# A change to a kernel

A Trainium2 kernel in Tile for eight cores. Each change is traced through the code before it is run; then its result is given, and at the end why.

## The inputs

From the reference program:

~~~python
D_MODEL = 1024
BATCH = 1
SEQ = 256
DEPTH = 2
D_MIX = D_MODEL
D_MLSTM = D_MIX // 2
D_SB = D_MIX - D_MLSTM
H_MLSTM = 4
DH_MLSTM = D_MLSTM // H_MLSTM
H_SB = 8
DH_SB = D_SB // H_SB
CONV_K = 4
MLSTM_CHUNK = 64
SB_BLOCK = 128
P_IN = 4 * D_MLSTM + 2 * H_MLSTM + 3 * D_SB
D_FF_DENSE = 2752
N_EXPERTS = 8
TOP_K = 2
D_FF_EXPERT = 3584
N_DENSE_LAYERS = (DEPTH + 1) // 2
N_MOE_LAYERS = DEPTH // 2
EPS = 1e-6
M_INIT = -1e30
kernel_name = 'hybrid_mlstm_stickbreak_moe'
_drawn_inputs = setup_float32
def setup_float32(seed: int = 0) -> dict:
    key = jax.random.key(0)
    ks = jax.random.split(key, 20)
    f32 = jnp.float32
    nrm = lambda k, shape, fan_in: jax.random.normal(k, shape, f32) * (fan_in ** -0.5)
    return {
        'x': jax.random.normal(ks[0], (BATCH, SEQ, D_MODEL), f32),
        'norm_mix_g': 1.0 + 0.02 * jax.random.normal(ks[1], (DEPTH, D_MODEL), f32),
        'w_in': nrm(ks[2], (DEPTH, D_MODEL, P_IN), D_MODEL),
        'b_igate': 0.1 * jax.random.normal(ks[3], (DEPTH, H_MLSTM), f32),
        'b_fgate': 3.0 + 3.0 * jax.random.uniform(ks[4], (DEPTH, H_MLSTM), f32),
        'conv_w': nrm(ks[5], (DEPTH, CONV_K, 2 * D_MLSTM), CONV_K),
        'conv_b': 0.02 * jax.random.normal(ks[6], (DEPTH, 2 * D_MLSTM), f32),
        'g_mlstm': 1.0 + 0.02 * jax.random.normal(ks[7], (DEPTH, D_MLSTM), f32),
        'g_sb': 1.0 + 0.02 * jax.random.normal(ks[8], (DEPTH, D_SB), f32),
        'w_out': nrm(ks[9], (DEPTH, D_MIX, D_MODEL), D_MIX),
        'norm_ffn_g': 1.0 + 0.02 * jax.random.normal(ks[10], (DEPTH, D_MODEL), f32),
        'ffn_w_gate': nrm(ks[11], (N_DENSE_LAYERS, D_MODEL, D_FF_DENSE), D_MODEL),
        'ffn_w_up': nrm(ks[12], (N_DENSE_LAYERS, D_MODEL, D_FF_DENSE), D_MODEL),
        'ffn_w_down': nrm(ks[13], (N_DENSE_LAYERS, D_FF_DENSE, D_MODEL), D_FF_DENSE),
        'w_router': nrm(ks[14], (N_MOE_LAYERS, D_MODEL, N_EXPERTS), D_MODEL),
        'moe_w_gate': nrm(ks[15], (N_MOE_LAYERS, N_EXPERTS, D_MODEL, D_FF_EXPERT), D_MODEL),
        'moe_w_up': nrm(ks[16], (N_MOE_LAYERS, N_EXPERTS, D_MODEL, D_FF_EXPERT), D_MODEL),
        'moe_w_down': nrm(ks[17], (N_MOE_LAYERS, N_EXPERTS, D_FF_EXPERT, D_MODEL), D_FF_EXPERT),
        'norm_final_g': 1.0 + 0.02 * jax.random.normal(ks[18], (D_MODEL,), f32),
    }
def setup_float32(seed=0):
    import zlib
    import numpy as np
    out = dict(_drawn_inputs(seed))
    spreads = {}
    factors = {'b_igate': 38.205,
     'conv_b': 3.439,
     'g_mlstm': 2.902,
     'norm_final_g': 8.381,
     'g_sb': 3.972,
     'norm_ffn_g': 3.289}
    for name, (base, spread) in spreads.items():
        noise = np.random.default_rng([zlib.crc32(name.encode()), seed]).standard_normal(out[name].shape)
        drawn = base * np.exp(spread * noise) if base else spread * noise
        out[name] = __import__('jax').numpy.asarray(drawn.astype(out[name].dtype))
    for name, factor in factors.items():
        out[name] = (out[name] * factor).astype(out[name].dtype)
    return out
def setup_inputs():
    return {k: jnp.asarray(v).astype(jnp.bfloat16) for k, v in setup_float32(0).items()}
~~~

## The kernel

This version passes the check below. Parts that the changes do not touch are left out, as marked.

~~~python
import math
from concourse import bass, mybir
from concourse.masks import make_identity
from concourse.kernels.custom_comms.mesh import tile_mesh_allgather_device, tile_mesh_alltoall_device
G = [list(range(8))]
C3 = ("core_a", "core_b", "hbm")
AF = mybir.ActivationFunctionType
ALU = mybir.AluOpType
BF = mybir.dt.bfloat16
F32 = mybir.dt.float32
EPS = 1e-6
SILU = "silu_and_others"
LNEXP = "natural_log_exp_and_others"
NEG = -1e30
WARM = 12
NW = 704
FFT = [(0, 128), (128, 128), (256, 88)]
SLOTS = 128
def input_shard_spec():
    return {
        "w_out": (None, None, C3),
        "ffn_w_gate": (None, None, C3),
        "ffn_w_up": (None, None, C3),
        "ffn_w_down": (None, C3, None),
        "moe_w_gate": (None, C3, None, None),
        "moe_w_up": (None, C3, None, None),
        "moe_w_down": (None, C3, None, None),
    }
def kernel(tc, ins, outs):
    nc = tc.nc
    V, S, PE, GP = nc.vector, nc.scalar, nc.tensor, nc.gpsimd
# ... lines 32 to 37 left out
    P, W, PSP = [p.__enter__() for p in pools]
    def ps(shape=(128, 512), dt=F32, tag="ps", bufs=4):
        return PSP.tile(list(shape), dt, name="ps", tag=tag, bufs=bufs)
    cnt = [0]
    def wt(shape, dt, name, bufs=1):
        return W.tile(list(shape), dt, name=name, tag=name, bufs=bufs)
    def allgather(o, i, pat="R p f -> S p R f"):
        tile_mesh_allgather_device(tc, o, i, pat, replica_groups=G)
    def gather2(*items):
        with tc.collective(replica_groups=G, shared_outs=[o[:] for o, _, _ in items], sems=len(items)) as cc:
            for sem, (o, i, pat) in zip(cc.sems, items):
                cc.remote_dma_broadcast_einops(o[:], i[:], remote_sem=sem, repeat=pat)
            for sem, (o, i, pat) in zip(cc.sems, items):
                cc.wait_inc(sem, 16, acquire=[o[:]])
    def gate(d, g, why="pace"):
        tc.add_manual_dep(
            d.ins, g.ins.name, mybir.DependencyInfo(mybir.DependencyClass.Sync, mybir.DependencyReason.DATA), reason=why
        )
    epsc = P.tile([128, 1], F32, name="epsc")
    V.memset(epsc[:], EPS)
    lneps = P.tile([128, 1], F32, name="lneps")
    V.memset(lneps[:], math.log(EPS))
    def rsq(o, i, eps=True):
        if eps:
            S.activation(o, i, AF.Ln, bias=epsc[0 : o.shape[0], :])
        else:
            S.activation(o, i, AF.Ln)
        return S.activation(o, o, AF.Exp, scale=-0.5)
    def tt(o, a, b, op):
        V.tensor_tensor(o, a, b, op)
    spid = nc.sync.partition_id()
    vpid = nc.vector.partition_id()
    iden = P.tile([128, 128], BF, name="iden")
    make_identity(nc, iden[:])
    blk = [None] * 14
    NB = 4
    NEXT = [0]
    def load_part3(b, w, after=None):
        c = slice(512 * (b % 7), 512 * (b % 7) + 512)
        if w < 2:
            t = P.tile([128, 8, 512], BF, name="mg", tag=("mg", "mu")[w], bufs=NB)
            src = ins[("moe_w_gate", "moe_w_up")[w]][0, 0, :, c].rearrange("(k p) n -> p k n", p=128)
        else:
            t = P.tile([128, 4, 1024], BF, name="md", tag="md", bufs=NB)
            src = ins["moe_w_down"][0, 0, c, :].rearrange("(k p) n -> p k n", p=128)
        h = t.shape[1] // 2
        for a in (0, h):
            d = nc.sync.dma_start(out=t[:, a : a + h], in_=src[:, a : a + h])
            if after is not None:
                gate(d, after)
        if w == 0:
            blk[b] = []
        blk[b].append(t)
    def load_next(n, after=None):
        for _ in range(n):
            load_part3(*divmod(NEXT[0], 3), after)
            NEXT[0] += 1
    L0cm = tc.sbuf_pool(name="l0", bufs=1, side="right")
    L0 = L0cm.__enter__()
    def load_win(wi, l, eng, pid, after=None, part=None):
        w = ins["w_in"]
        def col(off, n):
            return w[l, :, bass.ds(off, n)].rearrange("(k p) n -> p k n", p=128)
        m = pid // 2
        def one(dst, off, n):
            d = eng.dma_start(out=wi[:, :, dst : dst + n], in_=col(off, n))
            if after is not None:
                gate(d, after)
        if part != 1:
            one(448, pid * 64 + 2056, 64)
            one(512, pid * 64 + 2568, 64)
            d = eng.dma_start(out=ifg[:, l], in_=w[l, :, 2048:2056].rearrange("(k p) n -> p k n", p=128))
            if after is not None:
                gate(d, after)
# ... lines 112 to 120 left out
    ifg = P.tile([128, 2, 8, 8], BF, name="ifg")
    xt = L0.tile([128, 2, 1024], BF, name="xt", tag="xt")
    for t in range(2):
        nc.sync.dma_start(out=xt[:, t, :], in_=ins["x"][0, t * 128 : (t + 1) * 128, :])
    NROW = 24
    rows = L0.tile([NROW, 128], BF, name="rows")
    GP.memset(rows[:], 0.0)
    smallb = P.tile([128, 16], BF, name="smallb")
    small = P.tile([128, NROW + 16], F32, name="small")
    rowb = P.tile([1, 2, 2, 128], BF, name="rowb")
    V.memset(smallb[:], 0.0)
    nrow = [0]
    def rload(src, n, w=128, o=0):
        c = nrow[0]
        nrow[0] += n
        nc.sync.dma_start(out=rows[c : c + n, o : o + w], in_=src)
        return c
    rows0 = L0.tile([8, 128], BF, name="rows0")
    nc.sync.dma_start(out=rows0[:], in_=ins["norm_mix_g"][0, :].rearrange("(k p) -> k p", p=128))
    wi0 = L0.tile([128, 8, NW], BF, name="wi0")
    wi1 = P.tile([128, 8, NW], BF, name="wi1")
# ... lines 142 to 144 left out
    load_win(wi0, 0, nc.sync, spid, part=0)
# ... lines 146 to 155 left out
    load_win(wi0, 0, nc.sync, spid, part=1)
# ... lines 157 to 162 left out
    def load_gfb(after):
        gfb = M.tile([128, 256], BF, name="gfb")
        for q in range(4):
            d = nc.sync.dma_start(
                out=gfb[32 * q : 32 * q + 32, :],
                in_=ins["norm_final_g"][256 * q : 256 * q + 256].rearrange("(o f) -> o f", o=1).to_broadcast([32, 256]),
            )
            gate(d, after)
        return gfb
    def load_wout(l, pool, after=None):
        t = pool.tile([128, 8, 128], BF, name=f"wo{l}")
        for h in range(2):
            d = nc.sync.dma_start(
                out=t[64 - 64 * h : 128 - 64 * h],
                in_=ins["w_out"][l, 512 * h : 512 * h + 512, :].rearrange("(r p) n -> p r n", p=64),
            )
            if after is not None:
                gate(d, after)
        return t
    wo = [load_wout(0, L0), None]
    fg = L0.tile([128, 8, 344], BF, name="fg")
    fu = L0.tile([128, 8, 344], BF, name="fu")
    fd = L0.tile([128, 3, 1024], BF, name="fd")
# ... lines 186 to 190 left out
    def tri(name, dt, fill_in, fill_out, pat, cm, op):
        t = P.tile([128, 128], dt, name=name)
        GP.memset(t[:], fill_in)
        GP.affine_select(out=t[:], in_=t[:], compare_op=op, fill=fill_out, base=0, pattern=[[pat, 128]], channel_multiplier=cm)
        return t
# ... lines 196 to 198 left out
    neg1 = P.tile([128, 128], F32, name="neg1")
    V.memset(neg1[:], -1.0)
    onef = P.tile([128, 128], F32, name="onef")
    V.memset(onef[:], 1.0)
    zerof = P.tile([64, 256], F32, name="zerof")
    V.memset(zerof[:], 0.0)
    inv1k = P.tile([128, 128], F32, name="inv1k")
    V.memset(inv1k[:], 1.0 / 1024)
    oneb = P.tile([128, 256], BF, name="oneb")
    V.memset(oneb[:], 1.0)
    mean_s = P.tile([64, 128], BF, name="mean_s")
    V.memset(mean_s[:, 0:64], 1.0 / 64)
    V.memset(mean_s[:, 64:128], 0.0)
    mean_m = P.tile([128, 128], BF, name="mean_m")
    V.memset(mean_m[:, 0:64], 0.0)
    V.memset(mean_m[:, 64:128], 1.0 / 128)
    half1 = P.tile([1, 128], BF, name="half1")
    V.memset(half1[:, 0:64], 0.0)
    V.memset(half1[:, 64:128], 1.0)
    epsh = P.tile([128, 1], F32, name="epsh")
    V.memset(epsh[0:64], EPS)
    V.memset(epsh[64:128], 0.0)
    lno = P.tile([128, 256], F32, name="lno")
    V.memset(lno[0:64], 0.0)
    tri_pos = iota_i = selb = sel17 = fsum = None
    def late_constants():
        nonlocal tri_pos, iota_i, selb, sel17, fsum
        tri_pos = tri("tri_pos", BF, 1.0, 0.0, 1, -1, ALU.is_gt)
        iota_i = P.tile([128, 128], F32, name="iota_i")
        GP.iota(iota_i[:], pattern=[[1, 128]], base=0, channel_multiplier=0, allow_small_or_imprecise_dtypes=True)
        selm = P.tile([128, 32], F32, name="selm")
        V.tensor_reduce(selm[:, 0:16], iden[:].rearrange("p (r j) -> p j r", j=16), mybir.AxisListType.X, ALU.add)
        V.memset(selm[:, 16:32], 0.0)
        selb = P.tile([128, 2, 32], BF, name="selb")
        V.memset(selb[:], 0.0)
        for t in range(2):
            V.tensor_copy(selb[:, t, 16 * t : 16 * t + 16], selm[:, 0:16])
        sel17 = P.tile([128, 17], F32, name="sel17")
        V.tensor_copy(sel17[:, 0:16], selm[:, 0:16])
        V.tensor_copy(sel17[:, 16:17], selm[:, bass.ds(vpid, 1)])
        fsum = P.tile([128, 128], F32, name="fsum")
        for a in range(4):
            for b in range(4):
                V.tensor_scalar(
                    fsum[32 * a : 32 * a + 32, 32 * b : 32 * b + 32], iden[32 * a : 32 * a + 32, 32 * a : 32 * a + 32],
                    1.0 / 1024, None, ALU.mult,
                )
    def gate_cols(l, wi):
        for j, c in enumerate((576, 608)):
            V.tensor_copy(wi[:, :, c : c + 1], ifg[:, l, :, bass.ds(vpid // 2 + 4 * j, 1)])
    def sc(c, p0=0, p1=128):
        return small[p0:p1, c : c + 1]
    g0 = P.tile([128, 8], F32, name="g0")
    pt = ps((128, 256), BF)
    PE.transpose(pt[:, 0:8], rows0[:], iden[0:8, 0:8])
    V.tensor_copy(g0[:], pt[:, 0:8])
    ss = wt([128, 2], F32, "ss")
    rstd_t = wt([128, 2], F32, "rstd_t", 2)
    rstd_b = wt([128, 256], F32, "rstd_b", 2)
    sqx = L0.tile([128, 1024], BF, name="sqx", tag="act")
    xg = L0.tile([128, 8, 256], BF, name="xg", tag="xg")
    S.activation(sqx[:], xt[:, 0, :], AF.Square, accum_out=ss[:, 0:1])
    for k in range(8):
        pt = ps((128, 256), BF)
        for t in range(2):
            PE.transpose(pt[:, 128 * t : 128 * t + 128], xt[:, t, 128 * k : 128 * k + 128], iden[:])
        if k == 3:
            S.activation(sqx[:], xt[:, 1, :], AF.Square, accum_out=ss[:, 1:2])
        if k in (2, 4, 6):
            S.activation(xg[:, k, :], pt[:], AF.Copy, scale=g0[:, k : k + 1])
        else:
            V.tensor_scalar(xg[:, k, :], pt[:], g0[:, k : k + 1], None, ALU.mult)
    S.activation(rstd_t[:], ss[:], AF.Ln, scale=1.0 / 1024, bias=epsc[:])
    S.activation(rstd_t[:], rstd_t[:], AF.Exp, scale=-0.5)
    pb = ps()
    for t in range(2):
        dg = wt([128, 128], F32, "dg", 2)
        V.tensor_scalar(dg[:], iden[:], rstd_t[:, t : t + 1], None, ALU.mult)
        PE.matmul(pb[:, 128 * t : 128 * t + 128], lhsT=onef[:, 0:128], rhs=dg[:], start=True, stop=True)
    V.tensor_copy(rstd_b[:], pb[:, 0:256])
    gate_cols(0, wi0)
    def small_columns():
        pt = ps((128, 256), BF)
        PE.transpose(pt[:, 0:NROW], rows[:], iden[0:NROW, 0:NROW])
        V.tensor_copy(small[:, 0:NROW], pt[:, 0:NROW])
        V.tensor_copy(small[:, NROW : NROW + 16], smallb[:])
    cdiag = [[[None] * 4 for _ in range(2)] for _ in range(2)]
    cds = [L0.tile([128, 8, 128], BF, name="cd0"), P.tile([128, 8, 128], BF, name="cd1")]
    def conv_diag(l, eng):
        for j in range(2):
            for t in range(4):
                eng.tensor_scalar(cds[l][:, j * 4 + t, :], iden[:], sc(c_cw[l][j] + t), None, ALU.mult)
                cdiag[l][j][t] = cds[l][:, j * 4 + t, :]
    xo = L0.tile([128, 2, 128], BF, name="xo")
    V.tensor_copy(xo[:], xt[:, :, bass.ds(vpid * 128, 128)])
    hT = wt([128, 256], F32, "hT", 2)
    pt = ps((128, 256), BF)
    for t in range(2):
        PE.transpose(pt[:, 128 * t : 128 * t + 128], xo[:, t, :], iden[:])
    V.tensor_copy(hT[:], pt[:])
    rw = P.tile([128, 16], F32, name="rw")
    rwq = P.tile([128, 16], BF, name="rwq")
    def order(inst, after):
        tc.add_manual_dep(
            inst.ins, after.ins.name, mybir.DependencyInfo(mybir.DependencyClass.NoSync, mybir.DependencyReason.SCHED_ONLY),
            reason="table",
        )
        return inst
    def warm(src, n):
        pw = ps(tag="warm", bufs=1)
        for _ in range(n):
            PE.matmul(pw[:, 0:256], lhsT=iden[:], rhs=src[:, 0:256], start=True, stop=True)
    def norm_send(h, gcol):
        hg = wt([128, 256], BF, "hg")
        V.tensor_scalar(hg[:], h[:], gcol, None, ALU.mult)
        sq = wt([128, 256], BF, "sqh")
        S.activation(sq[:], h[:], AF.Square)
        pq = ps()
        PE.matmul(pq[0:1, 0:256], lhsT=oneb[:, 0:1], rhs=sq[:], start=True, stop=True)
        sqr = wt([1, 256], F32, "sqr")
        V.tensor_copy(sqr[:], pq[0:1, 0:256])
        hga = wt([128, 8, 256], BF, "gath", 2)
        part = wt([8, 256], F32, "part")
        gather2((hga, hg, "R p f -> S p R f"), (part, sqr, "R p f -> S (R p) f"))
        warm(hg, WARM)
        def stats(need_rt=True):
            pb = ps()
            PE.matmul(pb[:, 0:256], lhsT=inv1k[0:8, :], rhs=part[:], start=True, stop=True)
            rb = wt([128, 256], F32, "rstd_b", 2)
            last = rsq(rb[:], pb[:, 0:256])
            if not need_rt:
                return rb, last
            p2 = ps()
            for t in range(2):
                PE.matmul(p2[:, t : t + 1], lhsT=part[:, 128 * t : 128 * t + 128], rhs=inv1k[0:8, 0:1], start=True, stop=True)
            rt = wt([128, 2], F32, "rstd_t", 2)
            rsq(rt[:], p2[:, 0:2])
            return rb, rt
        return hga, stats
    def mixer(l, wi, xr, stats):
        def proj(o, c0, n):
            for k in range(8):
                m = PE.matmul(o, lhsT=wi[:, k, c0 : c0 + n], rhs=xr[:, k, :], start=(k == 0), stop=(k == 7))
            return m
        def acc(o, w, x, start=False, stop=False):
            PE.matmul(o, lhsT=w, rhs=x, start=start, stop=stop, skip_group_check=True)
        H0, H1, F = slice(0, 64), slice(64, 128), slice(32, 33)
# ... lines 346 to 369 left out
        S.activation(fa[F], oif[F], AF.Abs, bias=bfc)
        S.activation(fa[F], fa[F], AF.Exp, scale=-1.0)
        S.activation(fa[F], fa[F], AF.Ln, bias=1.0)
        mn = wt([33, 256], F32, "mn")
        V.tensor_scalar(mn[F], oif[F], bfc, 0.0, ALU.add, ALU.min)
        z = ps()
        acc(z[:, 0:128], iden[:], mask_strict[:], start=True)
        acc(z[:, 256:384], iden[:], mask_strict[:])
        acc(z[:, 0:256], sbk[:, 0:128], sbq[:])
# ... lines 379 to 389 left out
        pc = ps()
# ... lines 391 to 394 left out
        Fr = wt([1, 256], F32, "Fr")
        V.tensor_tensor_scan(Fr[:], mn[F], zerof[F], 0.0, ALU.add, ALU.add)
        S.activation(lno[H1], oif[H1], AF.Exp, scale=-1.0)
        S.activation(lno[H1], lno[H1], AF.Ln, bias=1.0)
        sp = wt([128, 384], F32, "sp")
        V.scalar_tensor_tensor(sp[:], z[:, 0:384], 0.0, za[:], ALU.max, ALU.add)
        pv = ps()
        def values(t):
            for k in range(8):
                PE.matmul(
                    pv[:, 256 * t : 256 * t + 192], lhsT=xr[:, k, 128 * t : 128 * t + 128], rhs=wi[:, k, 256:448],
                    start=(k == 0), stop=(k == 7),
                )
# ... lines 408 to 411 left out
        ec = wt([128, 512], F32, "ec")
# ... lines 413 to 417 left out
        Gr = wt([1, 256], F32, "Gr")
        V.tensor_tensor_scan(Gr[:], ar[:], ar[:], -3.0e38, ALU.max, ALU.max)
        values(1)
        vm = wt([128, 2, 192], BF, "vm")
        aT = wt([128, 384], BF, "aT")
        S.activation(aT[:], z[:, 0:384], AF.Exp)
        qk = wt([128, 512], BF, "qk")
        tt(qk[:], pc[:], ec[:], ALU.mult)
# ... lines 426 to 435 left out
        wd = wt([128, 384], F32, "wd")
        S.activation(wd[:, 0:256], pd[:, 0:256], AF.Exp, bias=ac[:, 0:1])
        S.activation(wd[:, 256:384], pd[:, 256:384], AF.Exp, bias=ac[:, 1:2])
        for t in range(2):
            S.activation(vm[:, t, :], pv[:, 256 * t : 256 * t + 192], AF.Copy, scale=rt[:, t : t + 1])
        pS = ps()
        PE.matmul(pS[:, 0:256], lhsT=qk[:, 256:384], rhs=qk[:, 0:256], start=True, stop=True)
        PE.matmul(pS[:, 256:384], lhsT=qk[:, 384:512], rhs=qk[:, 128:256], start=True, stop=True)
        sw = wt([128, 384], BF, "sw")
        V.scalar_tensor_tensor(sw[:], pS[:, 0:384], 128.0 ** -0.5, wd[:], ALU.mult, ALU.mult)
        nm = wt([1, 256], F32, "nm")
        tt(nm[:], Fr[:], Gr[:], ALU.add)
        em = wt([1, 256], F32, "em")
        S.activation(em[:], nm[:], AF.Exp, scale=-2.0, bias=lneps[0:1])
        pn = ps()
        PE.matmul(pn[H0, 0:256], lhsT=vm[:, 0, 128:192], rhs=aT[:, 0:256], start=True, stop=False, skip_group_check=True)
        PE.matmul(pn[H0, 128:256], lhsT=vm[:, 1, 128:192], rhs=aT[:, 256:384], start=False, stop=True, skip_group_check=True)
        sqs = wt([64, 256], BF, "sqs")
        S.activation(sqs[:], pn[H0, 0:256], AF.Square)
# ... lines 455 to 458 left out
        PE.matmul(pnf[:, 0:256], lhsT=vm[:, 0, 0:128], rhs=sw[:, 0:256], start=True, stop=False)
        PE.matmul(pnf[:, 128:256], lhsT=vm[:, 1, 0:128], rhs=sw[:, 256:384], start=False, stop=True)
        d2 = wt([1, 256], F32, "d2")
        S.activation(d2[:], pden[0:1, 0:256], AF.Square, scale=EPS ** 0.5)
        sqn = wt([128, 256], BF, "sqn")
        S.activation(sqn[:], pnf[:, 0:256], AF.Square)
        PE.matmul(pn[H1, 0:256], lhsT=vm[:, 0, 64:128], rhs=sw[:, 0:256], start=True, stop=False, skip_group_check=True)
        PE.matmul(pn[H1, 128:256], lhsT=vm[:, 1, 64:128], rhs=sw[:, 256:384], start=False, stop=True, skip_group_check=True)
        d2b = wt([1, 256], BF, "d2b")
        tt(d2b[:], d2[:], em[:], ALU.max)
        pm = ps()
        PE.matmul(pm[:, 0:256], lhsT=mean_s[0:64, :], rhs=sqs[:], start=True, stop=False)
        PE.matmul(pm[:, 0:256], lhsT=mean_m[:], rhs=sqn[:], start=False, stop=False)
        PE.matmul(pm[:, 0:256], lhsT=half1[:], rhs=d2b[:], start=False, stop=True)
        warm(sqn, WARM)
        dd = wt([128, 256], F32, "dd")
# ... lines 475 to 477 left out
        mixed = wt([128, 256], BF, "mixed")
        V.scalar_tensor_tensor(mixed[:], pn[:, 0:256], sc(c_g + l), dd[:], ALU.mult, ALU.mult)
        return mixed
    def out_proj(l, mixed, h):
        mx = wt([128, 8, 256], BF, "gath", 2)
        allgather(mx[:], mixed[:])
        warm(mixed, WARM)
        po = ps()
        for r in range(8):
            PE.matmul(po[:, 0:256], lhsT=wo[l][:, r, :], rhs=mx[:, r, :], start=(r == 0), stop=(r == 7))
        hn = wt([128, 256], F32, "hT", 2)
        tt(hn[:], po[:, 0:256], h[:], ALU.add)
        return hn
    with tc.manual_schedule(engines={mybir.EngineType.PE, mybir.EngineType.Activation, mybir.EngineType.DVE}):
        mixed = mixer(0, wi0, xg, lambda: (rstd_b, rstd_t))
# ... lines 493 to 499 left out
    hga, stats = norm_send(h, sc(c_gffn))
    act = L0.tile([128, 3, 256], BF, name="act", tag="act")
# ... lines 502 to 513 left out
        last = order(S.activation(t1[0:n], t1[0:n], AF.Silu), last)
# ... lines 515 to 518 left out
    snd = L0.tile([128, 8, 256], BF, name="snd", tag="xt")
    rcv = L0.tile([128, 8, 256], BF, name="rcv", tag="xg")
# ... lines 521 to 532 left out
    tile_mesh_alltoall_device(tc, rcv[:], snd[:], replica_groups=G)
    pr = ps()
    for r in range(8):
        PE.matmul(pr[:, 0:256], lhsT=iden[:], rhs=rcv[:, r, :], start=(r == 0), stop=(r == 7))
    hn = wt([128, 256], F32, "hT", 2)
    tt(hn[:], pr[:, 0:256], h[:], ALU.add)
    h = hn
    hga, stats = norm_send(h, sc(c_gmix + 1))
    L0cm.__exit__(None, None, None)
    Mcm = tc.sbuf_pool(name="moe", bufs=1, side="right")
    M = Mcm.__enter__()
    with tc.manual_schedule(engines={mybir.EngineType.PE, mybir.EngineType.Activation, mybir.EngineType.DVE}):
        mixed = mixer(1, wi1, hga, stats)
    h = out_proj(1, mixed, h)
    def mt(shape, dt, name, bufs=1, tag=None):
        return M.tile(list(shape), dt, name=name, tag=tag or name, bufs=bufs)
    sq = mt([128, 256], BF, "sqh")
    S.activation(sq[:], h[:], AF.Square)
    hb = mt([128, 2, 256], BF, "hb")
# ... lines 552 to 560 left out
    pt = ps((128, 512), BF)
# ... lines 562 to 567 left out
    hta = mt([128, 8, 256], BF, "hta", tag="hr")
    gather2((part, plr, "R p f -> S (R p) f"), (hta, ht, "R p f -> S p R f"))
    warm(hb[:, 0], WARM)
    hz = mt([128, 2, 1024], BF, "hz")
# ... lines 572 to 581 left out
    r2t = mt([128, 2], F32, "r2t")
    S.activation(r2t[:], plg[:, 0:64].rearrange("p (a b) -> p a b", a=2)[:, :, 8], AF.Ln, scale=1.0 / 1024, bias=epsc[:])
    S.activation(r2t[:], r2t[:], AF.Exp, scale=-0.5)
    m8 = mt([128, 2, 8], F32, "m8")
    for t in range(2):
# ... lines 587 to 589 left out
    mskb = mt([128, 2], BF, "mskb")
    V.tensor_copy(mskb[:], msk[:])
    pp = ps()
    PE.matmul(pp[:, 0:2], lhsT=tri_pos[:], rhs=mskb[:], start=True, stop=False, skip_group_check=True)
    PE.matmul(pp[:, 1:2], lhsT=oneb[:, 0:128], rhs=mskb[:, 0:1], start=False, stop=True, skip_group_check=True)
    pos = mt([128, 2], F32, "pos")
    V.tensor_copy(pos[:], pp[:, 0:2])
    yt = mt([128, 2, 8, 128], BF, "yt")
    hv = hta[:].rearrange("p r (t f) -> p r t f", t=2)
    for t in range(2):
        for hf in range(2):
            o, i = yt[:, t, 4 * hf : 4 * hf + 4], hv[:, 4 * hf : 4 * hf + 4, t, :]
            if t:
                last = S.activation(o, i, AF.Copy, scale=r2t[:, t : t + 1])
            else:
                V.tensor_scalar(o, i, r2t[:, t : t + 1], None, ALU.mult)
    comb = mt([128, 2], F32, "comb")
    def combine():
        dl = mt([128, 2, 2], F32, "dl")
        tt(dl[:, 0, :], m8[:, :, 1], m8[:, :, 0], ALU.subtract)
        tt(dl[:, 1, :], lg[:, :, 16], m8[:, :, 0], ALU.subtract)
        for i in range(2):
            tt(dl[:, i, :], dl[:, i, :], r2t[:], ALU.mult)
        last = S.activation(dl[:], dl[:], AF.Exp)
        V.tensor_scalar(dl[:, 0, :], dl[:, 0, :], 1.0, None, ALU.add)
        V.reciprocal(dl[:, 0, :], dl[:, 0, :])
        tt(comb[:], dl[:, 1, :], dl[:, 0, :], ALU.mult)
        tt(comb[:], comb[:], msk[:], ALU.mult)
        return last
    def dispatch(ps_, ysel, pct):
        Pm = mt([128, 2, 128], BF, "Pm")
        Pc = mt([128, 2, 128], BF, "Pc")
        for t in range(2):
            V.tensor_scalar(Pm[:, t, :], iota_i[:], ps_[:, t : t + 1], msk[:, t : t + 1], ALU.is_equal, ALU.mult)
        for q in range(2):
            pg = ps()
            for k in range(4):
                for t in range(2):
                    PE.matmul(pg[:, 128 * k : 128 * k + 128], lhsT=yt[:, t, 4 * q + k, :], rhs=Pm[:, t, :], start=(t == 0), stop=(t == 1))
            o = ysel[:, 4 * q : 4 * q + 4, :]
            (S.copy if q else V.tensor_copy)(o, pg[:].rearrange("p (k s) -> p k s", k=4))
        for t in range(2):
            V.tensor_scalar(Pc[:, t, :], iota_i[:], ps_[:, t : t + 1], comb[:, t : t + 1], ALU.is_equal, ALU.mult)
        pt = ps((128, 256), BF)
        for t in range(2):
            PE.transpose(pt[:, 128 * t : 128 * t + 128], Pc[:, t, :], iden[:])
        V.tensor_copy(pct[:].rearrange("p (t s i) -> p t s i", t=2, i=16), pt[:].rearrange("p (s t i) -> p t s i", t=2, i=16))
    def hidden(g, u, f0, ysel, last=None):
        pg = ps()
        for i in range(2):
            c = slice(128 * (f0 + i), 128 * (f0 + i) + 128)
            for c0, w in ((0, g), (256, u)):
                for k in range(8):
                    PE.matmul(pg[:, c0 + 128 * i : c0 + 128 * i + 128], lhsT=w[:, k, c], rhs=ysel[:, k, :], start=(k == 0), stop=(k == 7))
        sg = mt([128, 256], F32, "sg", 2)
        act = S.activation(sg[:], pg[:, 0:256], AF.Silu)
        if last is not None:
            order(act, last)
        ma = mt([128, 256], BF, "ma", 2)
        tt(ma[:], sg[:], pg[:, 256:512], ALU.mult)
        return ma, act
    def experts(first, ysel, last):
        pdn = [ps(tag="acc", bufs=2) for _ in range(2)]
        for b in range(7):
            if first + b >= 4:
                for i in range(3):
                    load_part3(first + b, i)
            g, u, d = blk[first + b]
            for f2 in range(2):
                ma, last = hidden(g, u, 2 * f2, ysel, last)
                for i in range(2):
                    f4 = 2 * f2 + i
                    for hf in range(2):
                        PE.matmul(
                            pdn[hf][:], lhsT=ma[:, 128 * i : 128 * i + 128], rhs=d[:, f4, 512 * hf : 512 * hf + 512],
                            start=(b == 0 and f4 == 0), stop=(b == 6 and f4 == 3),
                        )
        yo = mt([128, 1024], BF, "yo")
        V.tensor_copy(yo[:, 0:512], pdn[0][:])
        last = order(S.copy(yo[:, 512:1024], pdn[1][:]), last)
        return yo, last
    ysel = mt([128, 8, 128], BF, "ysel")
    pct = mt([128, 256], BF, "pct")
    last = order(combine(), last)
    dispatch(pos, ysel, pct)
    pcn = ps()
    PE.matmul(pcn[0:1, 0:2], lhsT=oneb[:, 0:1], rhs=mskb[:], start=True, stop=True)
    cf = mt([1, 2], F32, "cf")
    V.tensor_copy(cf[:], pcn[0:1, 0:2])
    tt(cf[:, 0:1], cf[:, 0:1], cf[:, 1:2], ALU.add)
    ci = mt([1, 1], mybir.dt.int32, "ci")
    V.tensor_copy(ci[:], cf[:, 0:1])
    count = nc.values_load(ci[0:1, 0:1], min_val=0, max_val=256, skip_runtime_bounds_check_because="a count of 256 tokens")
    last = order(S.preload_act_table_set(SILU), last)
    yo, last = experts(0, ysel, last)
    s2 = mt([128, 2, 1024], BF, "s2")
    r2 = mt([128, 2, 1024], BF, "r2", tag="hr")
    for t in range(2):
        for hf in range(2):
# ... lines 689 to 692 left out
    with tc.If(count > SLOTS):
        pos2 = mt([128, 2], F32, "pos2")
        V.tensor_scalar(pos2[:], pos[:], -1.0 * SLOTS, None, ALU.add)
        ysel2 = mt([128, 8, 128], BF, "ysel")
        pct2 = mt([128, 256], BF, "pct")
        dispatch(pos2, ysel2, pct2)
        acc = mt([128, 1024], F32, "acc")
        V.memset(acc[:], 0.0)
        with tc.For_i(0, 14, 1) as it:
            g = P.tile([128, 8, 256], BF, name="g2", tag="mg", bufs=NB)
            u = P.tile([128, 8, 256], BF, name="u2", tag="mu", bufs=NB)
            d = P.tile([128, 2, 1024], BF, name="d2", tag="md", bufs=NB)
# ... lines 705 to 722 left out
    tick = mt([1, 1], BF, "tick")
    order(S.preload_act_table_set(LNEXP), S.copy(tick[:], s2[0:1, 0, 0:1]))
# ... lines 725 to 746 left out
    Mcm.__exit__(None, None, None)
# ... lines 748 to 750 left out
~~~

## The check

Each version is built for the chip and then run in the instruction-level simulator with its race detector on. The run must end, and the outputs must be finite and agree with the reference within bounds. A version can fail by a data race, a semaphore race, a deadlock, NaN or inf, wrong values, a read of memory that it has not written, or a refusal by the build. The simulator fills memory that was never written with NaN and refuses most reads of bytes that still belong to an earlier tile. Tile gives a tile its slot at its first write; tiles of one tag take their slots in the order in which the code first writes them, while other ready work may be reordered; a deadlock over slots is found when the kernel is built.

## Change 1, to the kernel above

~~~diff
--- before.py
+++ after.py
@@ -12,7 +12,6 @@
 SILU = "silu_and_others"
 LNEXP = "natural_log_exp_and_others"
 NEG = -1e30
-WARM = 12
 NW = 704
 FFT = [(0, 128), (128, 128), (256, 88)]
 SLOTS = 128
@@ -43,6 +42,8 @@
         return W.tile(list(shape), dt, name=name, tag=name, bufs=bufs)
     def allgather(o, i, pat="R p f -> S p R f"):
         tile_mesh_allgather_device(tc, o, i, pat, replica_groups=G)
+    manual = tc.manual_schedule(engines={mybir.EngineType.PE, mybir.EngineType.Activation, mybir.EngineType.DVE})
+    manual.__enter__()
     def gather2(*items):
         with tc.collective(replica_groups=G, shared_outs=[o[:] for o, _, _ in items], sems=len(items)) as cc:
             for sem, (o, i, pat) in zip(cc.sems, items):
@@ -67,9 +68,11 @@
         V.tensor_tensor(o, a, b, op)
     spid = nc.sync.partition_id()
     vpid = nc.vector.partition_id()
+    wide = P.tile([128, 256], BF, name="wide")
+    V.memset(wide[:], 0.0)
     iden = P.tile([128, 128], BF, name="iden")
     make_identity(nc, iden[:])
-    blk = [None] * 14
+    blk = [None] * 7
     NB = 4
     NEXT = [0]
     def load_part3(b, w, after=None):
@@ -106,9 +109,6 @@
         if part != 1:
             one(448, pid * 64 + 2056, 64)
             one(512, pid * 64 + 2568, 64)
-            d = eng.dma_start(out=ifg[:, l], in_=w[l, :, 2048:2056].rearrange("(k p) n -> p k n", p=128))
-            if after is not None:
-                gate(d, after)
             one(640, pid * 64 + 1536, 64)
         if part == 0:
             return
@@ -135,6 +135,8 @@
         nrow[0] += n
         nc.sync.dma_start(out=rows[c : c + n, o : o + w], in_=src)
         return c
+    for l in range(2):
+        nc.sync.dma_start(out=ifg[:, l], in_=ins["w_in"][l, :, 2048:2056].rearrange("(k p) n -> p k n", p=128))
     rows0 = L0.tile([8, 128], BF, name="rows0")
     nc.sync.dma_start(out=rows0[:], in_=ins["norm_mix_g"][0, :].rearrange("(k p) -> k p", p=128))
     wi0 = L0.tile([128, 8, NW], BF, name="wi0")
@@ -248,6 +250,11 @@
             V.tensor_copy(wi[:, :, c : c + 1], ifg[:, l, :, bass.ds(vpid // 2 + 4 * j, 1)])
     def sc(c, p0=0, p1=128):
         return small[p0:p1, c : c + 1]
+    def warm(src, n=1):
+        pw = ps(tag="warm", bufs=1)
+        for _ in range(n):
+            PE.matmul(pw[:, 0:256], lhsT=iden[:], rhs=src[:, 0:256], start=True, stop=True)
+    warm(wide, 8)
     g0 = P.tile([128, 8], F32, name="g0")
     pt = ps((128, 256), BF)
     PE.transpose(pt[:, 0:8], rows0[:], iden[0:8, 0:8])
@@ -257,25 +264,31 @@
     rstd_b = wt([128, 256], F32, "rstd_b", 2)
     sqx = L0.tile([128, 1024], BF, name="sqx", tag="act")
     xg = L0.tile([128, 8, 256], BF, name="xg", tag="xg")
-    S.activation(sqx[:], xt[:, 0, :], AF.Square, accum_out=ss[:, 0:1])
+    xo = L0.tile([128, 2, 128], BF, name="xo")
+    hT = wt([128, 256], F32, "hT", 2)
+    for t in range(2):
+        S.activation(sqx[:], xt[:, t, :], AF.Square, accum_out=ss[:, t : t + 1])
+    S.activation(rstd_t[:], ss[:], AF.Ln, scale=1.0 / 1024, bias=epsc[:])
+    S.activation(rstd_t[:], rstd_t[:], AF.Exp, scale=-0.5)
     for k in range(8):
         pt = ps((128, 256), BF)
         for t in range(2):
             PE.transpose(pt[:, 128 * t : 128 * t + 128], xt[:, t, 128 * k : 128 * k + 128], iden[:])
-        if k == 3:
-            S.activation(sqx[:], xt[:, 1, :], AF.Square, accum_out=ss[:, 1:2])
-        if k in (2, 4, 6):
+        if k in (5, 7):
             S.activation(xg[:, k, :], pt[:], AF.Copy, scale=g0[:, k : k + 1])
         else:
             V.tensor_scalar(xg[:, k, :], pt[:], g0[:, k : k + 1], None, ALU.mult)
-    S.activation(rstd_t[:], ss[:], AF.Ln, scale=1.0 / 1024, bias=epsc[:])
-    S.activation(rstd_t[:], rstd_t[:], AF.Exp, scale=-0.5)
     pb = ps()
     for t in range(2):
         dg = wt([128, 128], F32, "dg", 2)
         V.tensor_scalar(dg[:], iden[:], rstd_t[:, t : t + 1], None, ALU.mult)
         PE.matmul(pb[:, 128 * t : 128 * t + 128], lhsT=onef[:, 0:128], rhs=dg[:], start=True, stop=True)
     V.tensor_copy(rstd_b[:], pb[:, 0:256])
+    V.tensor_copy(xo[:], xt[:, :, bass.ds(vpid * 128, 128)])
+    pt = ps((128, 256), BF)
+    for t in range(2):
+        PE.transpose(pt[:, 128 * t : 128 * t + 128], xo[:, t, :], iden[:])
+    V.tensor_copy(hT[:], pt[:])
     gate_cols(0, wi0)
     def small_columns():
         pt = ps((128, 256), BF)
@@ -289,13 +302,6 @@
             for t in range(4):
                 eng.tensor_scalar(cds[l][:, j * 4 + t, :], iden[:], sc(c_cw[l][j] + t), None, ALU.mult)
                 cdiag[l][j][t] = cds[l][:, j * 4 + t, :]
-    xo = L0.tile([128, 2, 128], BF, name="xo")
-    V.tensor_copy(xo[:], xt[:, :, bass.ds(vpid * 128, 128)])
-    hT = wt([128, 256], F32, "hT", 2)
-    pt = ps((128, 256), BF)
-    for t in range(2):
-        PE.transpose(pt[:, 128 * t : 128 * t + 128], xo[:, t, :], iden[:])
-    V.tensor_copy(hT[:], pt[:])
     rw = P.tile([128, 16], F32, name="rw")
     rwq = P.tile([128, 16], BF, name="rwq")
     def order(inst, after):
@@ -304,10 +310,6 @@
             reason="table",
         )
         return inst
-    def warm(src, n):
-        pw = ps(tag="warm", bufs=1)
-        for _ in range(n):
-            PE.matmul(pw[:, 0:256], lhsT=iden[:], rhs=src[:, 0:256], start=True, stop=True)
     def norm_send(h, gcol):
         hg = wt([128, 256], BF, "hg")
         V.tensor_scalar(hg[:], h[:], gcol, None, ALU.mult)
@@ -320,7 +322,7 @@
         hga = wt([128, 8, 256], BF, "gath", 2)
         part = wt([8, 256], F32, "part")
         gather2((hga, hg, "R p f -> S p R f"), (part, sqr, "R p f -> S (R p) f"))
-        warm(hg, WARM)
+        warm(hg, 15)
         def stats(need_rt=True):
             pb = ps()
             PE.matmul(pb[:, 0:256], lhsT=inv1k[0:8, :], rhs=part[:], start=True, stop=True)
@@ -417,12 +419,6 @@
         V.scalar_tensor_tensor(ar[:], oif[0:1], bic, Fr[:], ALU.add, ALU.subtract)
         Gr = wt([1, 256], F32, "Gr")
         V.tensor_tensor_scan(Gr[:], ar[:], ar[:], -3.0e38, ALU.max, ALU.max)
-        values(1)
-        vm = wt([128, 2, 192], BF, "vm")
-        aT = wt([128, 384], BF, "aT")
-        S.activation(aT[:], z[:, 0:384], AF.Exp)
-        qk = wt([128, 512], BF, "qk")
-        tt(qk[:], pc[:], ec[:], ALU.mult)
         pac = ps()
         for t in range(2):
             PE.matmul(pac[:, t : t + 1], lhsT=ar[:, 128 * t : 128 * t + 128], rhs=onef[0:1, 0:1], start=True, stop=True)
@@ -433,35 +429,41 @@
         acc(pd[:, 256:384], neg1[0:1, :], Gr[:, 128:256], stop=True)
         ac = wt([128, 2], F32, "ac")
         V.tensor_copy(ac[:], pac[:, 0:2])
+        nm = wt([1, 256], F32, "nm")
+        tt(nm[:], Fr[:], Gr[:], ALU.add)
+        values(1)
+        vm = wt([128, 2, 192], BF, "vm")
         wd = wt([128, 384], F32, "wd")
         S.activation(wd[:, 0:256], pd[:, 0:256], AF.Exp, bias=ac[:, 0:1])
         S.activation(wd[:, 256:384], pd[:, 256:384], AF.Exp, bias=ac[:, 1:2])
         for t in range(2):
             S.activation(vm[:, t, :], pv[:, 256 * t : 256 * t + 192], AF.Copy, scale=rt[:, t : t + 1])
+        qk = wt([128, 512], BF, "qk")
+        tt(qk[:], pc[:], ec[:], ALU.mult)
+        aT = wt([128, 384], BF, "aT")
+        S.activation(aT[:], z[:, 0:384], AF.Exp)
+        em = wt([1, 256], F32, "em")
+        S.activation(em[:], nm[:], AF.Exp, scale=-2.0, bias=lneps[0:1])
         pS = ps()
         PE.matmul(pS[:, 0:256], lhsT=qk[:, 256:384], rhs=qk[:, 0:256], start=True, stop=True)
         PE.matmul(pS[:, 256:384], lhsT=qk[:, 384:512], rhs=qk[:, 128:256], start=True, stop=True)
         sw = wt([128, 384], BF, "sw")
         V.scalar_tensor_tensor(sw[:], pS[:, 0:384], 128.0 ** -0.5, wd[:], ALU.mult, ALU.mult)
-        nm = wt([1, 256], F32, "nm")
-        tt(nm[:], Fr[:], Gr[:], ALU.add)
-        em = wt([1, 256], F32, "em")
-        S.activation(em[:], nm[:], AF.Exp, scale=-2.0, bias=lneps[0:1])
         pn = ps()
-        PE.matmul(pn[H0, 0:256], lhsT=vm[:, 0, 128:192], rhs=aT[:, 0:256], start=True, stop=False, skip_group_check=True)
-        PE.matmul(pn[H0, 128:256], lhsT=vm[:, 1, 128:192], rhs=aT[:, 256:384], start=False, stop=True, skip_group_check=True)
-        sqs = wt([64, 256], BF, "sqs")
-        S.activation(sqs[:], pn[H0, 0:256], AF.Square)
         pden = ps()
         PE.matmul(pden[0:1, 0:256], lhsT=oneb[:, 0:1], rhs=sw[:, 0:256], start=True, stop=False)
         PE.matmul(pden[0:1, 128:256], lhsT=oneb[:, 0:1], rhs=sw[:, 256:384], start=False, stop=True)
         pnf = ps()
         PE.matmul(pnf[:, 0:256], lhsT=vm[:, 0, 0:128], rhs=sw[:, 0:256], start=True, stop=False)
         PE.matmul(pnf[:, 128:256], lhsT=vm[:, 1, 0:128], rhs=sw[:, 256:384], start=False, stop=True)
+        PE.matmul(pn[H0, 0:256], lhsT=vm[:, 0, 128:192], rhs=aT[:, 0:256], start=True, stop=False, skip_group_check=True)
+        PE.matmul(pn[H0, 128:256], lhsT=vm[:, 1, 128:192], rhs=aT[:, 256:384], start=False, stop=True, skip_group_check=True)
         d2 = wt([1, 256], F32, "d2")
         S.activation(d2[:], pden[0:1, 0:256], AF.Square, scale=EPS ** 0.5)
         sqn = wt([128, 256], BF, "sqn")
         S.activation(sqn[:], pnf[:, 0:256], AF.Square)
+        sqs = wt([64, 256], BF, "sqs")
+        S.activation(sqs[:], pn[H0, 0:256], AF.Square)
         PE.matmul(pn[H1, 0:256], lhsT=vm[:, 0, 64:128], rhs=sw[:, 0:256], start=True, stop=False, skip_group_check=True)
         PE.matmul(pn[H1, 128:256], lhsT=vm[:, 1, 64:128], rhs=sw[:, 256:384], start=False, stop=True, skip_group_check=True)
         d2b = wt([1, 256], BF, "d2b")
@@ -470,26 +472,26 @@
         PE.matmul(pm[:, 0:256], lhsT=mean_s[0:64, :], rhs=sqs[:], start=True, stop=False)
         PE.matmul(pm[:, 0:256], lhsT=mean_m[:], rhs=sqn[:], start=False, stop=False)
         PE.matmul(pm[:, 0:256], lhsT=half1[:], rhs=d2b[:], start=False, stop=True)
-        warm(sqn, WARM)
+        warm(sqn, 15)
         dd = wt([128, 256], F32, "dd")
         S.activation(dd[:], pm[:, 0:256], AF.Ln, bias=epsh[:])
         V.scalar_tensor_tensor(dd[:], dd[:], -0.5, lno[:], ALU.mult, ALU.subtract)
         S.activation(dd[:], dd[:], AF.Exp)
         mixed = wt([128, 256], BF, "mixed")
         V.scalar_tensor_tensor(mixed[:], pn[:, 0:256], sc(c_g + l), dd[:], ALU.mult, ALU.mult)
+        warm(mixed, 18)
         return mixed
     def out_proj(l, mixed, h):
         mx = wt([128, 8, 256], BF, "gath", 2)
         allgather(mx[:], mixed[:])
-        warm(mixed, WARM)
         po = ps()
         for r in range(8):
             PE.matmul(po[:, 0:256], lhsT=wo[l][:, r, :], rhs=mx[:, r, :], start=(r == 0), stop=(r == 7))
+        warm(mx[:, 0], 7)
         hn = wt([128, 256], F32, "hT", 2)
         tt(hn[:], po[:, 0:256], h[:], ALU.add)
         return hn
-    with tc.manual_schedule(engines={mybir.EngineType.PE, mybir.EngineType.Activation, mybir.EngineType.DVE}):
-        mixed = mixer(0, wi0, xg, lambda: (rstd_b, rstd_t))
+    mixed = mixer(0, wi0, xg, lambda: (rstd_b, rstd_t))
     late_constants()
     h = out_proj(0, mixed, hT)
     conv_diag(1, GP)
@@ -530,19 +532,20 @@
             S.copy(snd[:, 2 * r2 : 2 * r2 + 2, :], pd[:].rearrange("p (a b) -> p a b", a=2))
         else:
             V.tensor_copy(snd[:, 2 * r2 : 2 * r2 + 2, :], pd[:].rearrange("p (a b) -> p a b", a=2))
+    warm(fd[:, 0], 20)
     tile_mesh_alltoall_device(tc, rcv[:], snd[:], replica_groups=G)
     pr = ps()
     for r in range(8):
         PE.matmul(pr[:, 0:256], lhsT=iden[:], rhs=rcv[:, r, :], start=(r == 0), stop=(r == 7))
     hn = wt([128, 256], F32, "hT", 2)
+    warm(rcv[:, 0], 7)
     tt(hn[:], pr[:, 0:256], h[:], ALU.add)
     h = hn
     hga, stats = norm_send(h, sc(c_gmix + 1))
     L0cm.__exit__(None, None, None)
     Mcm = tc.sbuf_pool(name="moe", bufs=1, side="right")
     M = Mcm.__enter__()
-    with tc.manual_schedule(engines={mybir.EngineType.PE, mybir.EngineType.Activation, mybir.EngineType.DVE}):
-        mixed = mixer(1, wi1, hga, stats)
+    mixed = mixer(1, wi1, hga, stats)
     h = out_proj(1, mixed, h)
     def mt(shape, dt, name, bufs=1, tag=None):
         return M.tile(list(shape), dt, name=name, tag=tag or name, bufs=bufs)
@@ -567,7 +570,7 @@
     part = mt([128, 256], F32, "lpart")
     hta = mt([128, 8, 256], BF, "hta", tag="hr")
     gather2((part, plr, "R p f -> S (R p) f"), (hta, ht, "R p f -> S p R f"))
-    warm(hb[:, 0], WARM)
+    warm(hb[:, 0], 10)
     hz = mt([128, 2, 1024], BF, "hz")
     GP.memset(hz[:], 0.0)
     V.tensor_copy(hz[:, :, bass.ds(vpid * 128, 128)], pt[:, 256:512].rearrange("p (t f) -> p t f", t=2))
@@ -582,6 +585,7 @@
     r2t = mt([128, 2], F32, "r2t")
     S.activation(r2t[:], plg[:, 0:64].rearrange("p (a b) -> p a b", a=2)[:, :, 8], AF.Ln, scale=1.0 / 1024, bias=epsc[:])
     S.activation(r2t[:], r2t[:], AF.Exp, scale=-0.5)
+    warm(hb[:, 0], 6)
     m8 = mt([128, 2, 8], F32, "m8")
     for t in range(2):
         V.max(m8[:, t, :], lg[:, t, 0:8])
@@ -592,17 +596,19 @@
     pp = ps()
     PE.matmul(pp[:, 0:2], lhsT=tri_pos[:], rhs=mskb[:], start=True, stop=False, skip_group_check=True)
     PE.matmul(pp[:, 1:2], lhsT=oneb[:, 0:128], rhs=mskb[:, 0:1], start=False, stop=True, skip_group_check=True)
+    warm(hb[:, 0], 6)
+    yt = mt([128, 2, 8, 128], BF, "yt")
+    hv = hta[:].rearrange("p r (t f) -> p r t f", t=2)
+    def scale_tokens(t, hf):
+        o, i = yt[:, t, 4 * hf : 4 * hf + 4], hv[:, 4 * hf : 4 * hf + 4, t, :]
+        if t:
+            return V.tensor_scalar(o, i, r2t[:, t : t + 1], None, ALU.mult)
+        return S.activation(o, i, AF.Copy, scale=r2t[:, t : t + 1])
+    scale_tokens(0, 0)
+    scale_tokens(1, 0)
+    last = scale_tokens(0, 1)
     pos = mt([128, 2], F32, "pos")
     V.tensor_copy(pos[:], pp[:, 0:2])
-    yt = mt([128, 2, 8, 128], BF, "yt")
-    hv = hta[:].rearrange("p r (t f) -> p r t f", t=2)
-    for t in range(2):
-        for hf in range(2):
-            o, i = yt[:, t, 4 * hf : 4 * hf + 4], hv[:, 4 * hf : 4 * hf + 4, t, :]
-            if t:
-                last = S.activation(o, i, AF.Copy, scale=r2t[:, t : t + 1])
-            else:
-                V.tensor_scalar(o, i, r2t[:, t : t + 1], None, ALU.mult)
     comb = mt([128, 2], F32, "comb")
     def combine():
         dl = mt([128, 2, 2], F32, "dl")
@@ -616,11 +622,12 @@
         tt(comb[:], dl[:, 1, :], dl[:, 0, :], ALU.mult)
         tt(comb[:], comb[:], msk[:], ALU.mult)
         return last
-    def dispatch(ps_, ysel, pct):
+    def dispatch(ps_, ysel, first):
         Pm = mt([128, 2, 128], BF, "Pm")
-        Pc = mt([128, 2, 128], BF, "Pc")
         for t in range(2):
             V.tensor_scalar(Pm[:, t, :], iota_i[:], ps_[:, t : t + 1], msk[:, t : t + 1], ALU.is_equal, ALU.mult)
+        if first:
+            scale_tokens(1, 1)
         for q in range(2):
             pg = ps()
             for k in range(4):
@@ -628,6 +635,8 @@
                     PE.matmul(pg[:, 128 * k : 128 * k + 128], lhsT=yt[:, t, 4 * q + k, :], rhs=Pm[:, t, :], start=(t == 0), stop=(t == 1))
             o = ysel[:, 4 * q : 4 * q + 4, :]
             (S.copy if q else V.tensor_copy)(o, pg[:].rearrange("p (k s) -> p k s", k=4))
+    def scatter_matrix(ps_, pct):
+        Pc = mt([128, 2, 128], BF, "Pc")
         for t in range(2):
             V.tensor_scalar(Pc[:, t, :], iota_i[:], ps_[:, t : t + 1], comb[:, t : t + 1], ALU.is_equal, ALU.mult)
         pt = ps((128, 256), BF)
@@ -648,40 +657,53 @@
         ma = mt([128, 256], BF, "ma", 2)
         tt(ma[:], sg[:], pg[:, 256:512], ALU.mult)
         return ma, act
-    def experts(first, ysel, last):
+    def experts(ysel, last):
         pdn = [ps(tag="acc", bufs=2) for _ in range(2)]
-        for b in range(7):
-            if first + b >= 4:
+        count = None
+        def down(f2, ma, hfs=(0, 1)):
+            for hf in hfs:
+                for i in range(2):
+                    f4 = 2 * (f2 % 2) + i
+                    PE.matmul(
+                        pdn[hf][:], lhsT=ma[:, 128 * i : 128 * i + 128], rhs=blk[f2 // 2][2][:, f4, 512 * hf : 512 * hf + 512],
+                        start=(f2 == 0 and i == 0), stop=(f2 == 13 and i == 1),
+                    )
+        prev = None
+        for f2 in range(14):
+            b = f2 // 2
+            if f2 % 2 == 0 and b >= 4:
                 for i in range(3):
-                    load_part3(first + b, i)
-            g, u, d = blk[first + b]
-            for f2 in range(2):
-                ma, last = hidden(g, u, 2 * f2, ysel, last)
-                for i in range(2):
-                    f4 = 2 * f2 + i
-                    for hf in range(2):
-                        PE.matmul(
-                            pdn[hf][:], lhsT=ma[:, 128 * i : 128 * i + 128], rhs=d[:, f4, 512 * hf : 512 * hf + 512],
-                            start=(b == 0 and f4 == 0), stop=(b == 6 and f4 == 3),
-                        )
+                    load_part3(b, i)
+            ma, last = hidden(blk[b][0], blk[b][1], 2 * (f2 % 2), ysel, last)
+            if f2 == 0:
+                count = after_first()
+            else:
+                down(f2 - 1, prev)
+            prev = ma
         yo = mt([128, 1024], BF, "yo")
+        down(13, prev, (0,))
         V.tensor_copy(yo[:, 0:512], pdn[0][:])
+        down(13, prev, (1,))
         last = order(S.copy(yo[:, 512:1024], pdn[1][:]), last)
-        return yo, last
+        return yo, last, count
     ysel = mt([128, 8, 128], BF, "ysel")
     pct = mt([128, 256], BF, "pct")
-    last = order(combine(), last)
-    dispatch(pos, ysel, pct)
-    pcn = ps()
-    PE.matmul(pcn[0:1, 0:2], lhsT=oneb[:, 0:1], rhs=mskb[:], start=True, stop=True)
-    cf = mt([1, 2], F32, "cf")
-    V.tensor_copy(cf[:], pcn[0:1, 0:2])
-    tt(cf[:, 0:1], cf[:, 0:1], cf[:, 1:2], ALU.add)
-    ci = mt([1, 1], mybir.dt.int32, "ci")
-    V.tensor_copy(ci[:], cf[:, 0:1])
-    count = nc.values_load(ci[0:1, 0:1], min_val=0, max_val=256, skip_runtime_bounds_check_because="a count of 256 tokens")
+    dispatch(pos, ysel, True)
+    last = combine()
     last = order(S.preload_act_table_set(SILU), last)
-    yo, last = experts(0, ysel, last)
+    def count_tokens():
+        pcn = ps()
+        PE.matmul(pcn[0:1, 0:2], lhsT=oneb[:, 0:1], rhs=mskb[:], start=True, stop=True)
+        cf = mt([1, 2], F32, "cf")
+        V.tensor_copy(cf[:], pcn[0:1, 0:2])
+        tt(cf[:, 0:1], cf[:, 0:1], cf[:, 1:2], ALU.add)
+        ci = mt([1, 1], mybir.dt.int32, "ci")
+        V.tensor_copy(ci[:], cf[:, 0:1])
+        return nc.values_load(ci[0:1, 0:1], min_val=0, max_val=256, skip_runtime_bounds_check_because="a count of 256 tokens")
+    def after_first():
+        scatter_matrix(pos, pct)
+        return count_tokens()
+    yo, last, count = experts(ysel, last)
     s2 = mt([128, 2, 1024], BF, "s2")
     r2 = mt([128, 2, 1024], BF, "r2", tag="hr")
     for t in range(2):
@@ -695,7 +717,8 @@
         V.tensor_scalar(pos2[:], pos[:], -1.0 * SLOTS, None, ALU.add)
         ysel2 = mt([128, 8, 128], BF, "ysel")
         pct2 = mt([128, 256], BF, "pct")
-        dispatch(pos2, ysel2, pct2)
+        dispatch(pos2, ysel2, False)
+        scatter_matrix(pos2, pct2)
         acc = mt([128, 1024], F32, "acc")
         V.memset(acc[:], 0.0)
         with tc.For_i(0, 14, 1) as it:
@@ -744,6 +767,7 @@
     for q in range(4):
         dst = out[0, :, 256 * q : 256 * q + 256].rearrange("(r p) f -> p r f", p=32)
         (nc.sync if q % 2 else nc.scalar).dma_start(out=dst, in_=fin[32 * q : 32 * q + 32, :, :])
+    manual.__exit__(None, None, None)
     Mcm.__exit__(None, None, None)
     for p in reversed(pools):
         p.__exit__(None, None, None)
~~~

### Trace

1. Hunks in order.
 - `WARM` goes. `manual.__enter__()` now precedes everything and puts PE, Activation and DVE in code order until `manual.__exit__` near the end; two local `with tc.manual_schedule` blocks vanish.
 - `wide` [128,256] BF is new; `blk` shrinks from 14 to 7.
 - The `ifg` DMAs leave `load_win` for a loop over both layers.
 - `warm` moves up (tag "warm", one bank).
 - Prologue: both Squares, Ln and Exp come before the transposes; `xo`/`hT` come before `gate_cols`.
 - `norm_send`, `out_proj`, the all-to-all and the router get other `warm` counts.
 - Mixer: `pac`/`pd` move ahead of `values(1)`; `qk`, `aT`, `em`, `sqs` and the `pn[H0]` matmuls move later.
 - MoE: `scale_tokens`; `dispatch` split into `dispatch` and `scatter_matrix`; `experts` pipelined by one step, with the count read after f2=0.

2. Names. Is anything called before it exists? `ifg` is allocated before its new loop. `warm` uses `ps` and `iden`, both earlier. `after_first` is defined after `experts` but before `experts(ysel, last)` runs. `scatter_matrix` reads `comb`, and `combine()` is emitted before `experts`. All are bound.

3. Who writes the bytes that the new warms read? `wide` is memset whole. `fd[:, 0]` is the first 128-row slab of `fd`; `FFT` gives that slab 128 rows, so the short 88-row tail is not touched. `rcv[:, 0]` and `mx[:, 0]` follow their collectives and the matmuls that already read them. `pw` has no reader, and each matmul has `start=True`, on its own bank. Operands are BF in SBUF with 256 output columns, half a bank. Legal.

4. `ifg`. Does layer 1 lose a gate that protected something? `ifg` is a P tile with bufs 1 and one writer per `l`; `gate_cols` reads it after the DMA by a tracked dependency. The removed gate was pacing only. Closed.

5. Prologue. `sqx` is written by both Squares on one engine, and nobody reads it. `rstd_t` needs `ss[:, 0:2]`, and both columns precede Ln. Eight `pt` tiles rotate through 4 slots; the fifth waits for the k=0 read by DVE. k=5 and 7 go to Activation after Exp, which needs only `xt`. No PE result is awaited by Activation before those reads, so there is no ring. `pb`, then the `xo` transpose tile, follow in turn.

6. Mixer slots, tag "ps", 4. Can `pd` starve? Among the printed tiles, `z`, `pc` and `pv` are live when `pac` takes a slot. `z` now waits for `aT` and `pc` for `qk`, both after `wd`, which reads `pd`. `pd` takes the slot of `pac`, the first to come free. Its reader `V.tensor_copy(ac[:], pac[:, 0:2])` is written after the `pd` matmuls, but it is on DVE and needs only `pac`, which PE has issued earlier. DVE can run it while PE waits on `pd`. No ring, though the slots are exactly full. The allocations between lines 346 and 417 are partly left out, so no more can be counted there.

7. Next `pS`: `wd`, `vm`, `qk` and `aT` are all earlier in code, so slots return. Then `pden`, `pnf` and `pn` fill to four with `pS`; `pm` takes the slot of `pS` after `sw`. `pn[H0]` and `pn[H1]` share a bank but different quadrants; the Trainium skill's PSUM page says a `first_mm` clears the bits only in the quadrants written, so the second start does not spoil the first group. Within H0 the order start=True, then start=False on 128:256, is kept. `nm` precedes `em`. Closed.

8. MoE tokens. `yt` has four pieces: (0,0), (1,0) and (0,1) before `pos`, and (1,1) inside `dispatch(pos, ysel, True)` before the gather matmuls. The second `dispatch` passes False and finds `yt` complete. All four are written once.

9. Slots here: `pp`, two `pg`, then hidden's `pg`. If `lg` is a PSUM view of `plg`, it lives until `combine()`, making four with `pp` and both `pg`; combine comes before hidden. It fits.

10. Expert loop. f2=0: hidden(0), scatter, count, no down. f2=1: hidden(1), `down(0)`. `ma` has 2 buffers: `ma`(2) needs `ma`(0), whose last reader `down(0)` is earlier in PE order. f2=8: `load_part3(4)` takes slots of block 0, last read by `down(1)` at f2=2. f2=13: b=6; `down(12)` in the loop, `down(13)` after it. Start is at f2=0, i=0 and stop at f2=13, i=1 for each `hf`, each with its own "acc" bank. `blk` indices stay in 0..6. `ci` comes from `pcn` and DVE alone; each engine that loads it waits on work earlier in code. Closed.

11. The enlarged manual region takes in every `order` call. Does each put the later-coded instruction after the earlier one? `order(act, last)`, `order(S.preload_act_table_set(SILU), last)` and the final `S.copy` with `last` agree with code order. One remains: `order(S.preload_act_table_set(LNEXP), S.copy(tick[:], s2[0:1, 0, 0:1]))`.

12. Python evaluates arguments left to right. The preload is therefore traced first, as `inst`; the copy is traced second, as `after`. `tc.add_manual_dep(inst.ins, after.ins.name, ...)` makes the preload depend on the copy: same argument order as `gate(d, g)`, where the DMA `d` waits for `g`. Both instructions are on Activation.

13. Did this line work before? It sat outside both manual blocks, so the scheduler could place the copy first and the preload second. Now `manual` is still open there: `manual.__exit__` follows the output DMAs. Code order for Activation demands preload before copy, and the dependency demands copy before preload. The head of Activation's list waits for an instruction behind it. No slot, semaphore value or data timing relieves that, and the `tick` line itself is unchanged.

14. Remaining places. `pos2` and the `If` body call the two split functions with the right arguments. The other left-out lines cannot be followed. Whether manual mode honours a SCHED_ONLY edge is not stated; the plain reading of a dependency is that it must.

15. Weighing. Data flow, slots and accumulation close. The two-instruction cycle on Activation is independent of inputs and schedule, and a builder that orders instructions would find it. Step 6's full slots rank far below. The forecast is a deadlock at build, with some chance that the edge is dropped and the version passes.

Verdict before the run: it deadlocks (chance of passing: 24 in 100).

### Result

The version deadlocked.

~~~text
concourse.bass_interp.DeadlockException: Deadlock detected!
Core 0, ins I-1955, InstLoadActFuncSet from kernel.py::747 deadlocked waiting for instruction I-1956, InstTensorCopy from kernel.py::747 to start in instruction I-1955
Core 0, ins I-1956, InstTensorCopy from kernel.py::747 deadlocked waiting for instruction I-1955, InstLoadActFuncSet from kernel.py::747 to start in instruction I-1956
Core 0, ins I-1974, InstActivation from kernel.py::758 deadlocked waiting for instruction I-1956, InstTensorCopy from kernel.py::747 to start in instruction I-1974
Core 0, ins I-1976, InstMatmult from kernel.py::760 deadlocked waiting for instruction I-1974, InstActivation from kernel.py::758 to complete in instruction I-1976
Core 0, ins I-1978, InstActivation from kernel.py::63 deadlocked waiting for instruction I-1976, InstMatmult from kernel.py::760 to complete in instruction I-1978
Core 0, ins I-1978, InstActivation from kernel.py::63 deadlocked waiting for instruction I-1974, InstActivation from kernel.py::758 to start in instruction I-1978
Core 0, ins I-1979, InstActivation from kernel.py::66 deadlocked waiting for instruction I-1978, InstActivation from kernel.py::63 to complete in instruction I-1979
Core 0, ins I-1981, InstTensorScalarPtr from kernel.py::764 deadlocked waiting for instruction I-1974, InstActivation from kernel.py::758 to complete in instruction I-1981
Core 0, ins I-1981, InstTensorScalarPtr from kernel.py::764 deadlocked waiting for instruction I-1979, InstActivation from kernel.py::66 to complete in instruction I-1981
Core 0, ins I-1987, InstRemoteDMABroadcastHostgenTriggerAnt from kernels/cu
~~~

## Trying a fix

Steps 12 and 13 found it. `InstLoadActFuncSet` I-1955 is the LNEXP preload and `InstTensorCopy` I-1956 the `tick` copy, both from line 747, each waiting for the other to start. A repair is to trace the copy first. The other printed `order` calls already name an earlier instruction.

~~~diff
--- before.py
+++ after.py
@@ -745,5 +745,6 @@
                 tt(o, po[:], o, ALU.add)
     tick = mt([1, 1], BF, "tick")
-    order(S.preload_act_table_set(LNEXP), S.copy(tick[:], s2[0:1, 0, 0:1]))
+    ticked = S.copy(tick[:], s2[0:1, 0, 0:1])
+    order(S.preload_act_table_set(LNEXP), ticked)
     tile_mesh_alltoall_device(tc, r2[:], s2[:], "R (S p) t f -> S (R p) t f", replica_groups=G)
     pf = ps()
~~~

The copy now precedes the preload in Activation's code order, the direction that the `order` edge already asks for, so the cycle is gone. The copy needs only `s2`, written earlier. No tile, slot or count changes. The build had already finished and the run stopped at this pair, so slots elsewhere look sound. What remains is the tail after line 747, partly left out, and wrong values or a race that the stop hid. A pass is likely. Chance of passing: 88 in 100.

The patched version passed the check.

The pass confirms that the pair on Activation was the only fault the check met: the patch touches nothing else. It removes the cycle and keeps every hunk. That `s2` is written before the copy rests in part on left-out lines (689 to 692 and the end of the `If` body), and the pass bears it out. The forecast's "The build had already finished" is false: the build stops while ordering instructions. No other printed place needs mending. Single hunks were not tested alone, and the patched version was not run on a chip.

## Why change 1 failed

Change 1 brought the `tick` line into the manual region. There Activation keeps code order, in which the preload comes before the copy, while the `order` edge makes the preload wait for the copy. Within a manual region, an added dependency may not make an instruction on a listed engine wait for a later one of the same engine in the region. The rule comes from `order`, which passes both instructions to `tc.add_manual_dep`, and from the message, which shows code order and the edge opposed. In the passing kernel the `tick` line stood outside both `with tc.manual_schedule` blocks, so the scheduler was free to place the copy first.

On a chip. The build stops while the instructions are being ordered, so no program exists and nothing reaches a chip.

The trace in hindsight. The forecast was right, and for the reported cause. Steps 11 to 13 decided it.

Step 1 is false on one point: it lists `em` among the lines that move later, but the diff moves `em` earlier, from after `sw` to before `pS`. Nothing in the forecast rested on that. Step 11 is false where it says "One remains": it also passes over the printed call `last = order(S.activation(t1[0:n], t1[0:n], AF.Silu), last)`, which the patched version keeps and which formed no cycle. Step 9 holds: `combine()` does come before the first `hidden`, and its four is an upper bound, since `pp` is freed by the copy into `pos` and each `pg` by its copy into `ysel`.

The result settles step 14's doubt: the SCHED_ONLY edge is honoured in manual mode. Step 6 rested in part on left-out lines. The patched version leaves all PSUM tags as the change had them and passes, so there is no ring over slots there; whether the slots are "exactly full" stays open.

To carry over. When a change widens a region that keeps an engine in code order, check each manual dependency inside it for direction, including the order in which Python evaluates nested instruction calls. A dependency between two engines needs the same check, since it can close a ring with their code orders.
